# A change to a kernel

A Trainium2 kernel in raw Bass. Each change is traced through the code before it is run; then its result is given, and at the end why.

## The inputs

From the reference program:

~~~python
D_MODEL = 1024
BATCH = 1
SEQ = 256
DEPTH = 4
N_MIXERS = 3
N_SSD = (DEPTH + 2) // 3
N_SC = (DEPTH + 1) // 3
N_NA = DEPTH // 3
SSD_EXPAND = 2
SSD_D_INNER = SSD_EXPAND * D_MODEL
SSD_HEAD_DIM = 64
SSD_HEADS = SSD_D_INNER // SSD_HEAD_DIM
SSD_GROUPS = 8
SSD_STATE = 128
SSD_CONV = 5
SSD_CHUNK = 128
SSD_CONV_DIM = SSD_D_INNER + 2 * SSD_GROUPS * SSD_STATE
SSD_IN_DIM = SSD_D_INNER + SSD_CONV_DIM + 2 * SSD_HEADS
DT_MIN = 1e-3
DT_MAX = 1e-1
SC_CONV = 3
GRID_W = 64
NA_HEADS = 16
NA_HEAD_DIM = D_MODEL // NA_HEADS
NA_WIN_ROWS = 8
NA_WIN_COLS = 16
NA_QCOL_BLOCK = 16
NA_KEY_COLS = NA_QCOL_BLOCK + NA_WIN_COLS
FFN_DIM = 4 * D_MODEL
EPS = 1e-5
kernel_name = 'hybrid_ssd_shortconv_natten_encoder'
~~~

The reference program's inputs, by name, type and shape:

~~~text
x: float32 [1, 256, 1024]
ln_mix_g: float32 [4, 1024]
ln_mix_b: float32 [4, 1024]
ln_ffn_g: float32 [4, 1024]
ln_ffn_b: float32 [4, 1024]
ffn_w_in: float32 [4, 1024, 4096]
ffn_w_out: float32 [4, 4096, 1024]
ssd_w_in: float32 [2, 1024, 6208]
ssd_conv_w: float32 [2, 5, 4096]
ssd_conv_b: float32 [2, 4096]
ssd_dt_bias: float32 [2, 2, 32]
ssd_a_log: float32 [2, 2, 32]
ssd_d: float32 [2, 32]
ssd_norm_w: float32 [2, 2048]
ssd_w_out: float32 [2, 2048, 1024]
sc_w_in: float32 [1, 1024, 3072]
sc_conv_w: float32 [1, 3, 1024]
sc_w_out: float32 [1, 1024, 1024]
na_w_qkv: float32 [1, 1024, 3072]
na_rpb: float32 [1, 16, 15, 31]
na_w_out: float32 [1, 1024, 1024]
~~~

## The kernel

This version passes the check below. Parts that the changes do not touch are left out, as marked.

~~~python
from contextlib import ExitStack
import concourse.bass as bass
from concourse import mybir
F32 = mybir.dt.float32
F32R = mybir.dt.float32r
ALU = mybir.AluOpType
ACT = mybir.ActivationFunctionType
AX = mybir.AxisListType
P = 128
D = 1024
SEQ = 256
NT = SEQ // P
# ... lines 13 to 17 left out
DI = 2 * D
HD = 64
HEADS = DI // HD
G = 8
NST = 128
HPG = HEADS // G
TAPS = 5
CONV_DIM = DI + 2 * G * NST
CT = CONV_DIM // P
GW = DI // G
# ... lines 28 to 31 left out
NAD = D // NAH
# ... lines 33 to 36 left out
KCOLS = 40
# ... lines 38 to 42 left out
COLS = UNIT // KT
RAW = 3
SPLIT = 4
ACTS = 4
# ... lines 47 to 54 stand in the diff
def plan_units(layers):
    units, subs = [], []
    def add(names, kind, j, b):
        names[(kind, b)] = len(units)
        units.append((kind, j, b))
    for i, (kind, j) in enumerate(layers):
# ... lines 61 to 70 stand in the diff
                if g == G - 1:
                    add(names, "z", j, g)
# ... lines 73 to 107 left out
def build(nc, x, ln_mix_g, ln_mix_b, ln_ffn_g, ln_ffn_b, ffn_w_in, ffn_w_out, ssd_w_in, ssd_conv_w,
# ... lines 109 to 129 left out
    with ExitStack() as ctx:
        def sb(name, shape, dt=F32):
            return ctx.enter_context(nc.sbuf_tensor(name, shape, dt))
        def sem(name):
            return ctx.enter_context(nc.semaphore(name))
        raw = sb("raw", [P, RAW, UNIT])
        w_high = sb("w_high", [P, SPLIT, UNIT], F32R)
        w_low = sb("w_low", [P, SPLIT, UNIT], F32R)
        xT = sb("xT", [P, KT, 2, SEQ], F32R)
# ... lines 139 to 145 stand in the diff
        tri_b = sb("ring_b", [P, 3, 512])
        tri_c = sb("ring_c", [P, 3, 512])
# ... lines 148 to 150 left out
        xsT = sb("xsT", [P, 2, 2, SEQ])
        gate = sb("gate", [P, 512])
        sq = sb("square", [P, 512])
        ident = sb("ident", [P, P])
        ones = sb("ones", [P, P])
        prefix = sb("prefix", [P, P])
        suffix = sb("suffix", [P, P])
        ssd_par = sb("ssd_par", [P, n_ssd, TAPS + 2, CT])
        sc_par = sb("sc_par", [P, SC_TAPS, KT])
        dt_bias = sb("dt_bias", [P, n_ssd, 2 * HEADS])
# ... lines 161 to 171 stand in the diff
        half_neg = sb("minus_half", [P, 2])
        att = sb("softmax_stats", [P, 4, 8])
        rows_dram = nc.dram_tensor("cumsum_dram", [n_ssd, 2 * HEADS, SEQ], F32, kind="Internal").ap()
        Y = [[ctx.enter_context(nc.psum_tensor(f"y{t}{n}", [P, 512], F32)) for n in range(2)] for t in range(NT)]
        A = [ctx.enter_context(nc.psum_tensor(f"acc{n}", [P, 512], F32)) for n in range(2)]
        I = [ctx.enter_context(nc.psum_tensor(f"inner{n}", [P, 512], F32)) for n in range(2)]
        raw_landed = [sem(f"raw_landed{n}") for n in range(RAW)]
        x_landed = [sem(f"x_landed{t}") for t in range(NT)]
# ... lines 180 to 182 left out
        e_landed = [sem(f"e_landed{n}") for n in range(2)]
        window_landed = [sem(f"window_landed{n}") for n in range(WINDOW_BUFS)]
        out_stored = sem("out_stored")
        w_high_done, w_low_done, w_used = sem("w_high_done"), sem("w_low_done"), sem("w_used")
# ... lines 187 to 190 left out
        xt_high, xt_low = sem("xt_high"), sem("xt_low")
        op_turned, op_high, op_low = sem("op_turned"), sem("op_high"), sem("op_low")
        relu_done, square_done = sem("relu_done"), sem("square_done")
        dt_biased, dt_exp = sem("dt_biased"), sem("dt_exp")
        a_steps, cs_acc, cs_copied, ncs_done = sem("a_steps"), sem("cs_acc"), sem("cs_copied"), sem("ncs_done")
        cs_turned, cs_rows = sem("cs_turned"), sem("cs_rows")
        pad_filled, first_tap, taps_done = sem("pad_filled"), sem("first_tap"), sem("taps_done")
# ... lines 198 to 204 stand in the diff
        qkv_done = sem("qkv_done")
        s_ready, s_biased, s_max, p_done = sem("s_ready"), sem("s_biased"), sem("s_max"), sem("p_done")
        pt_ready, pt_done, o_ready, o_done = sem("pt_ready"), sem("pt_done"), sem("o_ready"), sem("o_done")
        bias_done, prob_zeroed, p_scale = sem("bias_done"), sem("prob_zeroed"), sem("p_scale")
        act_step, dve_step, pool_step = sem("act_step"), sem("dve_step"), sem("pool_step")
        def f(ap):
            return ap.bitcast(F32)
        def spread(ap, dims):
            return bass.AP(ap.tensor, ap.offset, [list(ap.ap[0])] + dims)
        def views(base):
            return base.rearrange("p (a b) -> p a b", a=2)
        flat = E[:, :, :].rearrange("p a b -> p (a b)")
# ... lines 217 to 221 left out
        score_b = [th[:, n, 0:2 * KEYS] for n in range(2)]
        prob_b = [xsT[:, n, :, :].rearrange("p a b -> p (a b)") for n in range(2)]
# ... lines 224 to 230 stand in the diff
        extra = [names[("fi", HEAD_UNITS - 1)] for kind, _, names in subs if kind == "ffn"]
        acc_of = {u: A[k % 2] for k, u in enumerate(u for u in in_units if u not in extra)}
        acc_of.update({u: Y[0][0] for u in extra})
        inner_of = {}
# ... lines 235 to 240 left out
        def load_parameters(engine, j, landed):
# ... lines 242 to 247 left out
            engine.dma_start(dt_bias[:, j, :], ssd_dt_bias[j:j + 1].rearrange("a b c -> a (b c)")
                             .to_broadcast([P, 2 * HEADS])).then_inc(landed, 16)
            engine.dma_start(a_neg[:, j, :], ssd_a_log[j:j + 1].rearrange("a b c -> a (b c)")
                             .to_broadcast([P, 2 * HEADS])).then_inc(landed, 16)
# ... lines 252 to 260 stand in the diff
                    sp.wait_ge(w_low_done, u - RAW + 1)
                dst = raw[:, u % RAW, 0:k * n].rearrange("p (k n) -> p k n", k=k)
                if len(parts) == 1:
                    src = parts[0][0]
                    sp.dma_start(dst[:, 0:k // 2, :], src[:, 0:k // 2, :]).then_inc(raw_landed[u % RAW], 16)
                    sp.dma_start(dst[:, k // 2:k, :], src[:, k // 2:k, :]).then_inc(raw_landed[u % RAW], 16)
# ... lines 267 to 275 left out
        def _(pool):
# ... lines 277 to 291 left out
            own(nc.gpsimd.affine_select(out=suffix[:, :], in_=ones[:, :], compare_op=ALU.is_ge, fill=0.0,
                                        base=0, pattern=[[-1, P]], channel_multiplier=1))
# ... lines 294 to 296 left out
            head = [0]
            def load_gain_bias(s):
# ... lines 299 to 304 stand in the diff
                for t in range(NT):
                    pool.wait_ge(var_done, 2 * s + t + 1)
                    nc.gpsimd.tensor_tensor(small[:, 2 + t:3 + t], small[:, t:t + 1], half_neg[:, 0:1],
                                            ALU.pow).then_inc(rstd_done, 1)
            for s, (kind, j, names) in enumerate(subs):
                load_gain_bias(s)
                if kind == "ssd":
                    first = group[0]
                    rows = rows_dram[j]
                    pool.wait_ge(rows_stored, 16 * (first // G + 1))
                    def load_decays(g):
# ... lines 316 to 338 stand in the diff
                                                       factors, ALU.mult)
                    def scale_xs(g):
# ... lines 341 to 356 stand in the diff
                        own(nc.gpsimd.tensor_scalar(small[:, 6:8], small[:, 4:6], 1.0 / GW, EPS, ALU.mult, ALU.add))
# ... lines 358 to 376 stand in the diff
                    for n in range(2):
                        ins = nc.gpsimd.memset(prob_b[n], 0.0)
                    ins.then_inc(prob_zeroed, 1)
                    own(nc.gpsimd.memset(win_mask[:, :, :], 0.0))
                    for rho in range(ROWS):
                        v = win_mask[QCOLS * rho:QCOLS * (rho + 1), :, :]
                        for z, c0, c1, sign, base in ((0, 0, 24, 1, -31), (1, 0, KCOLS, 1, -23),
                                                      (0, 0, KCOLS, -1, 46), (1, 16, KCOLS, -1, 38)):
                            part = v[:, z, c0:c1]
                            own(nc.gpsimd.affine_select(out=part, in_=part, compare_op=ALU.is_ge, fill=GONE,
                                                        base=base + sign * c0, pattern=[[sign, c1 - c0]],
                                                        channel_multiplier=sign))
# ... lines 389 to 394 stand in the diff
                            dst = windows[QCOLS * rho:QCOLS * (rho + 1), h % WINDOW_BUFS, :, 0:WINDOW]
                            pool.dma_start(dst, src).then_inc(window_landed[h % WINDOW_BUFS], 16)
# ... lines 397 to 409 left out
        def _(pe):
# ... lines 411 to 417 left out
            def acc_bank(freed_by):
                k = acc_count[0] % 2
                acc_count[0] += 1
                take(("a", k), freed_by)
                return A[k]
            def inner_bank(key, freed_by, ring=(("i", 0), ("i", 1))):
                kind, k = ring[inn_count[0] % len(ring)]
                inn_count[0] += 1
                take((kind, k), freed_by)
                inner_of[key] = {"i": I, "a": A, "y": [Y[t][c] for t in range(NT) for c in range(2)]}[kind][k]
                return inner_of[key]
# ... lines 429 to 459 left out
            def used(mm):
                mm.then_inc(w_used, 1)
# ... lines 462 to 593 left out
            for s, (kind, j, names) in enumerate(subs):
                if kind == "ffn":
                    last = FFN // COLS - 1
                    head_units(s, [names[("fi", b)] for b in range(HEAD_UNITS)])
                    for b in range(HEAD_UNITS, last + 1):
# ... lines 599 to 608 left out
                        if b == MLP_LAG:
                            pe.wait_ge(relu_done, 16 * (s // 2) + HEAD_UNITS)
                        if b >= MLP_LAG:
                            out_unit(s, names[("fo", b - MLP_LAG)], first=(b == MLP_LAG))
                    tail(s, [names[("fo", last + 1 - q)] for q in range(MLP_LAG, 0, -1)])
# ... lines 614 to 620 stand in the diff
                        pe.wait_ge(a_steps, n0 // G + 1)
# ... lines 622 to 632 stand in the diff
                        bank = inner_bank(("cs_rows", j), (cs_rows, n0 // G + 1))
# ... lines 634 to 636 left out
                    def turn_xs(g):
                        m = n0 + g
                        pe.wait_ge(silu_done, silu_count("x", m))
                        bank = inner_bank(("xs", m), (xs_copied, m + 1))
                        for t in range(NT):
                            for c in range(2):
                                mm = nc.tensor.transpose(bank[:, t * GW + c * P:t * GW + (c + 1) * P],
                                                         xsT[:, m % 2, c, t * P:(t + 1) * P], ident[:, :])
                        mm.then_inc(xs_turned, 1)
# ... lines 646 to 670 stand in the diff
                        pe.wait_ge(scaled, m + 1)
                        bank = inner_bank(("op", o), (op_low, o + 1))
                        for c in range(2):
                            for t in range(NT):
# ... lines 675 to 712 stand in the diff
                    n["op"] += G
# ... lines 714 to 809 left out
        def _(act):
# ... lines 811 to 833 left out
            for s, (kind, j, names) in enumerate(subs):
# ... lines 835 to 866 left out
                elif kind == "ssd":
# ... lines 868 to 883 left out
                    def tanh_of(src, scale):
# ... lines 885 to 888 left out
                        nc.scalar.activation(th[:, m % 2, :], src, ACT.Tanh, scale=scale).then_inc(tanh_done, 1)
                    def conv_tanh():
# ... lines 891 to 911 stand in the diff
                        act.wait_ge(gated, m + 1)
                        if m:
                            act.wait_ge(rms_done, m)
                        for t in range(NT):
                            ins = nc.scalar.activation(sq[:, t * GW:(t + 1) * GW], gate[:, t * GW:(t + 1) * GW],
                                                       ACT.Square, accum_out=small[:, 4 + t:5 + t])
                        ins.then_inc(msq_done, 1)
                    def normalise(g):
                        act.wait_ge(rms_done, n0 + g + 1)
                        for t in range(NT):
                            v = gate[:, t * GW:(t + 1) * GW]
                            ins = nc.scalar.activation(v, v, ACT.Copy, scale=small[:, 8 + t:9 + t])
                        ins.then_inc(scaled, 1)
                    def gated_high(g):
                        o = n["op"] + g
                        n["turned"] += 1
                        act.wait_ge(op_turned, n["turned"])
                        dst = operand(o)
                        for c in range(2):
                            ins = nc.scalar.activation(dst[:, c, :], inner_of[("op", o)][:, c * SEQ:(c + 1) * SEQ],
                                                       ACT.Copy, scale=tap(j, TAPS + 1, 2 * g + c))
                        ins.then_inc(op_high, 1)
                    if s == 0:
# ... lines 935 to 937 left out
                        for q in range(n_ssd):
                            ins = nc.scalar.activation(a_neg[:, q, :], a_neg[:, q, :], ACT.Exp)
                        ins.then_inc(a_done, 1)
                        act.wait_ge(par_done, 2 * n_ssd + 1)
# ... lines 942 to 1012 stand in the diff
                    for b in range(5):
                        if b < 4:
# ... lines 1015 to 1017 left out
                            nc.scalar.activation(th[:, b % 2, :], bank[:, :], ACT.Copy).then_inc(sc_c, 1)
# ... lines 1019 to 1095 left out
        def _(dve):
            n = dict.fromkeys(["split", "step", "op", "turned", "grp", "conv", "th", "mlp"], 0)
            V = nc.vector
            def step(ins):
                ins.then_inc(dve_step, 1)
                n["step"] += 1
                return n["step"]
            def after(count):
                dve.wait_ge(dve_step, count)
            def chain(ins):
                after(step(ins))
# ... lines 1107 to 1159 left out
            for s, (kind, j, names) in enumerate(subs):
# ... lines 1161 to 1193 left out
                elif kind == "ssd":
# ... lines 1195 to 1197 left out
                    def time_constants():
# ... lines 1199 to 1209 left out
                        for q in (13, 11, 9, 7, 5, 3):
                            chain(V.scalar_tensor_tensor(out=e, in0=e, scalar=1.0 / q, in1=r2, op0=ALU.add, op1=ALU.mult))
# ... lines 1212 to 1217 stand in the diff
                    def taps(kind, g):
                        c = n["conv"]
# ... lines 1220 to 1235 left out
                    def silu(dst, half_y):
# ... lines 1237 to 1239 left out
                        V.scalar_tensor_tensor(out=dst, in0=th[:, m % 2, :], scalar=1.0, in1=half_y,
                                               op0=ALU.add, op1=ALU.mult).then_inc(silu_done, 1)
                    def gated_low(g):
                        o = n["op"] + g
                        dve.wait_ge(op_high, o + 1)
                        low, high = operand(o)
                        for c in range(2):
                            ins = V.scalar_tensor_tensor(out=low[:, c, :], in0=inner_of[("op", o)][:, c * SEQ:(c + 1) * SEQ],
# ... lines 1248 to 1272 stand in the diff
                    if s == 0:
                        split_to(3)
                        for q in range(n_ssd):
                            dve.wait_ge(par_turned, q + 1)
                            bank = inner_of[("par", q)]
                            V.tensor_scalar(ssd_par[:, q, 0:TAPS + 1, :], bank[:, 0:(TAPS + 1) * CT]
                                            .rearrange("p (a b) -> p a b", b=CT), 0.5, None, ALU.mult).then_inc(par_done, 1)
# ... lines 1280 to 1286 left out
                    def silu_z(g):
                        m = n0 + g
                        bank = result(names[("z", g)])
                        if m >= 3:
                            dve.wait_ge(gated, m - 2)
                        silu(tri_c[:, m % 3, :], bank[:, :])
                    def silu_bc(g, y):
                        m = n0 + g
                        if m >= 2:
                            dve.wait_ge(cb_ready, m - 1)
                        silu(tri_a[:, m % 2, :], y)
                    def silu_x(g, y):
                        m = n0 + g
# ... lines 1300 to 1343 stand in the diff
                elif kind == "conv":
# ... lines 1345 to 1431 left out
~~~

## The check

Each version is built for the chip and then run in the instruction-level simulator with its race detector on. The run must end, and the outputs must be finite and agree with the reference within bounds. A version can fail by a data race, a semaphore race, a deadlock, NaN or inf, wrong values, a read of memory that it has not written, or a refusal by the build. The simulator fills memory that was never written with NaN and refuses most reads of bytes that still belong to an earlier tile.

## Change 1, to the kernel above

~~~diff
--- before.py
+++ after.py
@@ -47,8 +47,9 @@
 HEAD_UNITS = 3
 MLP_LAG = 4
 AHEAD_OF_NORM = {"ffn": (0, 1), "ssd": (2, 3), "conv": (2, 3), "attn": (2, 3)}
-E_HEAD = 768
-E_PART = [(0, 256), (256, 128), (384, 256), (640, 128)]
+E_SIZE = 3072
+E_SLOT = 2 * HPG * SEQ
+TINY = 2.0e-38
 GONE = -3.0e38
 LAYERS = [("ssd", 0), ("conv", 0), ("attn", 0), ("ssd", 1)]
 QKV_ORDER = ("vqk", "qkv")
@@ -61,10 +62,10 @@
         names = {}
         if kind == "ssd":
             for g in range(G + 2):
+                if g == 0:
+                    add(names, "dt", j, 0)
                 if g < G - 1:
                     add(names, "z", j, g)
-                if g == 0:
-                    add(names, "dt", j, 0)
                 if g < G:
                     add(names, "bc", j, g)
                     add(names, "x", j, g)
@@ -139,7 +140,7 @@
         opT = sb("opT", [P, ACTS, 2, 2, SEQ], F32R)
         xs = sb("x_tokens", [P, NT, D])
         gb = sb("ln_gain_bias", [P, 2, D])
-        E = sb("E", [P, 2, HPG * E_HEAD])
+        E = sb("E", [P, 2, E_SIZE])
         ssd_rows = E[0:CT, 0, 0:n_ssd * (TAPS + 2) * P].rearrange("c (j q p) -> c j q p", j=n_ssd, p=P)
         sc_rows = E[0:KT, 1, 0:SC_TAPS * P].rearrange("c (q p) -> c q p", p=P)
         tri_a = sb("ring_a", [P, 3, 512])
@@ -161,11 +162,15 @@
         a_neg = sb("a_neg", [P, n_ssd, 2 * HEADS])
         skip = sb("skip", [P, n_ssd, HEADS])
         dts = sb("dts", [P, NT, 2 * HEADS])
-        dtt = xsT[:, :, :, :].rearrange("p a b c -> p (a b c)")[:, 0:6 * NT * 2 * HEADS].rearrange(
-            "p (q t c) -> p q t c", q=6, t=NT)
+        dtt = xsT[:, :, :, :].rearrange("p a b c -> p (a b c)")[:, 0:8 * NT * 2 * HEADS].rearrange(
+            "p (q t c) -> p q t c", q=8, t=NT)
         cs = sb("cumsum", [P, NT, 2 * HEADS])
         ncs = sb("neg_cumsum", [P, NT, 2 * HEADS])
         csT = sb("cumsum_rows", [2 * HEADS, SEQ])
+        to_end = sb("decay_to_end", [P, NT, HEADS])
+        from_end = sb("decay_from_end", [P, NT, HEADS])
+        apart = sb("directions_apart", [P, NT, HEADS])
+        own_token = sb("own_token", [P, 2, NT, HPG])
         stats = sb("stats", [P, 2, 6])
         mv = sb("mean_var", [P, 2])
         small = sb("small", [P, 16])
@@ -198,7 +203,10 @@
         tanh_done, silu_done = sem("tanh_done"), sem("silu_done")
         xs_turned, xs_copied = sem("xs_turned"), sem("xs_copied")
         xs_scaled, xs_skip = sem("xs_scaled"), sem("xs_skip")
-        e_masked, e_exp, cb_ready, g_done = sem("e_masked"), sem("e_exp"), sem("cb_ready"), sem("g_done")
+        dt_floor, dt_log, ends_done = sem("dt_floor"), sem("dt_log"), sem("ends_done")
+        e_shifted, e_exp, e_joined, cb_ready, g_done = sem("e_shifted"), sem("e_exp"), sem("e_joined"), sem("cb_ready"), sem("g_done")
+        cb_copied, cb_free, own_done = sem("cb_copied"), sem("cb_free"), sem("own_done")
+        off_ready, off_scaled, off_added = sem("off_ready"), sem("off_scaled"), sem("off_added")
         yg_ready, y_added, gated = sem("yg_ready"), sem("y_added"), sem("gated")
         msq_done, rms_done, scaled = sem("msq_done"), sem("rms_done"), sem("scaled")
         sc_c, sc_prod, sc_gated = sem("sc_c"), sem("sc_prod"), sem("sc_gated")
@@ -224,7 +232,15 @@
         probT_b = [conv[:, n, :, :].rearrange("p a b -> p (a b)") for n in range(2)]
         o_b = [gate[:, :], sq[:, :]]
         col0 = (GRID_W - KCOLS, 0)
-        xs_fwd, xs_bwd = tri_a[:, 2, :], tri_b[:, 2, :]
+        xs_end, xs_own = tri_a[:, 2, :], tri_b[:, 2, :]
+        def decay_slot(n):
+            return flat[:, (n % 2) * E_SLOT:(n % 2 + 1) * E_SLOT]
+        e0 = 2 * E_SLOT
+        cross = [flat[:, e0 + n * SEQ:e0 + (n + 1) * SEQ] for n in range(2)]
+        e0 += 2 * SEQ
+        y_off = flat[:, e0:e0 + 512]
+        e0 += 512
+        diag_out = flat[:, e0:e0 + P]
         n_par_dmas = (6, (n_ssd - 1) * 6 + 1)
         out_units = [u for u, (kind, _, _) in enumerate(units) if kind in ("so", "co", "no", "fo")]
         in_units = [u for u in range(len(units)) if u not in out_units]
@@ -252,9 +268,9 @@
             engine.dma_start(skip[:, j, :], ssd_d[j:j + 1].to_broadcast([P, HEADS])).then_inc(landed, 16)
         @block.sync
         def _(sp):
+            for t in range(NT):
+                sp.dma_start(xs[:, t, :], x[0, t * P:(t + 1) * P, :]).then_inc(x_landed[t], 16)
             for u in range(len(units)):
-                if u < NT:
-                    sp.dma_start(xs[:, u, :], x[0, u * P:(u + 1) * P, :]).then_inc(x_landed[u], 16)
                 parts, k, n = weight_parts(u)
                 if u >= RAW:
                     sp.wait_ge(w_high_done, u - RAW + 1)
@@ -299,6 +315,8 @@
                 g_src, b_src = (ln_ffn_g, ln_ffn_b) if s % 2 else (ln_mix_g, ln_mix_b)
                 if s:
                     pool.wait_ge(ln_out, 4 * s)
+                else:
+                    pool.wait_ge(w_used, 2)
                 pool.dma_start(gb[:, 0, :], g_src[s // 2:s // 2 + 1, :].to_broadcast([P, D])).then_inc(gb_landed, 16)
                 pool.dma_start(gb[:, 1, :], b_src[s // 2:s // 2 + 1, :].to_broadcast([P, D])).then_inc(gb_landed, 16)
             def ln_power(s):
@@ -316,23 +334,10 @@
                         n = first + g
                         if n >= 2:
                             pool.wait_ge(yg_ready, n - 1)
-                        slot = E[:, n % 2, :].rearrange("p (h e) -> p h e", h=HPG)
-                        for q, (off, width) in enumerate(E_PART):
-                            back = q in (1, 2)
-                            l0 = P if q == 3 else 0
-                            r0 = (HEADS if back else 0) + g * HPG
-                            src = rows[r0:r0 + HPG, l0:l0 + width]
-                            src = bass.AP(src.tensor, src.offset, [[0, P], [SEQ, HPG], [1, width]])
-                            pool.dma_start(slot[:, :, off:off + width], src).then_inc(e_landed[n % 2], 16)
-                    def mask_decays(g):
-                        n = first + g
-                        pool.wait_ge(e_landed[n % 2], 64 * (n // 2 + 1))
-                        slot = E[:, n % 2, :].rearrange("p (h e) -> p h e", h=HPG)
-                        for q, (off, sign) in enumerate(((0, 1), (256, -1), (384 + P, -1), (640, 1))):
-                            v = slot[:, :, off:off + P]
-                            ins = nc.gpsimd.affine_select(out=v, in_=v, compare_op=ALU.is_ge, fill=GONE, base=0,
-                                                          pattern=[[0, HPG], [sign, P]], channel_multiplier=-sign)
-                        ins.then_inc(e_masked, 1)
+                        for d in range(2):
+                            src = rows[d * HEADS + g * HPG:d * HEADS + (g + 1) * HPG, :]
+                            src = bass.AP(src.tensor, src.offset, [[0, P], [1, HPG * SEQ]])
+                            pool.dma_start(decay_slot(n)[:, d * HPG * SEQ:(d + 1) * HPG * SEQ], src).then_inc(e_landed[n % 2], 16)
                     def times_heads(dst, n, factors):
                         shape = [[GW, NT], [HD, HPG], [1, HD]]
                         return nc.gpsimd.tensor_tensor(spread(dst, shape), spread(tri_b[:, n % 2, :], shape),
@@ -341,16 +346,16 @@
                         n = first + g
                         pool.wait_ge(xs_copied, n + 1)
                         if n:
-                            pool.wait_ge(yg_ready, n)
-                        per_head = [[2 * HEADS, NT], [1, HPG], [0, HD]]
-                        times_heads(xs_fwd, n, spread(dts[:, 0, g * HPG:(g + 1) * HPG], per_head))
-                        c = HEADS + g * HPG
-                        times_heads(xs_bwd, n, spread(dts[:, 0, c:c + HPG], per_head)).then_inc(xs_scaled, 1)
-                    def skip_xs(g):
+                            pool.wait_ge(off_ready, n)
+                        times_heads(xs_end, n, spread(to_end[:, 0, g * HPG:(g + 1) * HPG],
+                                                      [[HEADS, NT], [1, HPG], [0, HD]])).then_inc(xs_scaled, 1)
+                    def own_xs(g):
                         n = first + g
-                        pool.wait_ge(xs_scaled, n + 1)
-                        times_heads(tri_b[:, n % 2, :], n, spread(skip[:, j, g * HPG:(g + 1) * HPG],
-                                                                  [[0, NT], [1, HPG], [0, HD]])).then_inc(xs_skip, 1)
+                        pool.wait_ge(own_done, n + 1)
+                        if n:
+                            pool.wait_ge(off_added, n)
+                        times_heads(xs_own, n, spread(own_token[:, n % 2, 0, :],
+                                                      [[HPG, NT], [1, HPG], [0, HD]])).then_inc(xs_skip, 1)
                     def rms_power(g):
                         n = first + g
                         pool.wait_ge(msq_done, n + 1)
@@ -358,19 +363,13 @@
                         nc.gpsimd.tensor_tensor(small[:, 8:10], small[:, 6:8], half_neg[:, :], ALU.pow).then_inc(rms_done, 1)
                     for g in range(2):
                         load_decays(g)
-                        mask_decays(g)
-                    for g in range(G - 1):
+                    pool.wait_ge(ends_done, first // G + 1)
+                    for g in range(G):
                         scale_xs(g)
-                        if g >= 1:
-                            rms_power(g - 1)
-                            load_decays(g + 1)
-                        skip_xs(g)
-                        if g >= 1:
-                            mask_decays(g + 1)
-                    scale_xs(G - 1)
-                    rms_power(G - 2)
-                    skip_xs(G - 1)
-                    rms_power(G - 1)
+                        own_xs(g)
+                        if g + 2 < G:
+                            load_decays(g + 2)
+                        rms_power(g)
                     group[0] += G
                 if s + 3 < len(subs) and subs[s + 3][0] == "attn":
                     zero = prob_b[0]
@@ -389,6 +388,7 @@
                     def load_window(h):
                         if h >= WINDOW_BUFS:
                             pool.wait_ge(bias_done, h - WINDOW_BUFS + 1)
+                        pool.wait_ge(relu_done, h + 1)
                         for rho in range(ROWS):
                             src = bass.AP(na_rpb.tensor, na_rpb.offset + (h * RPB_R + rho + ROWS) * RPB_C
                                           + WIN_C - 1 + col0[0] - GRID_W + 1, [[1, QCOLS], [8, 2], [1, WINDOW]])
@@ -614,7 +614,7 @@
                 elif kind == "ssd":
                     n0 = n["grp"]
                     n["grp"] += G
-                    head_units(s, [names[("z", 0)], names[("dt", 0)]])
+                    head_units(s, [names[("dt", 0)], names[("z", 0)]])
                     if s == 0:
                         turn_parameters()
                     def cumsum():
@@ -622,11 +622,10 @@
                         bank = inner_bank(("cs", j), (ncs_done, n0 // G + 1))
                         a = dtt[:, 5, :, :]
                         H = HEADS
-                        for t, c, terms in ((0, 0, ((prefix, 0),)), (0, H, ((suffix, 0), (ones, 1))),
-                                            (1, 0, ((ones, 0), (prefix, 1))), (1, H, ((suffix, 1),))):
-                            for i, (m, src) in enumerate(terms):
-                                mm = nc.tensor.matmul(bank[:, t * 2 * H + c:t * 2 * H + c + H], m[:, :], a[:, src, c:c + H],
-                                                      start=(i == 0), stop=(i == len(terms) - 1))
+                        for q, (m, t, c) in enumerate(((prefix, 0, 0), (suffix, 0, H), (prefix, 1, 0), (suffix, 1, H),
+                                                       (ones, 0, 0), (ones, 1, H))):
+                            mm = nc.tensor.matmul(bank[:, q * H:(q + 1) * H], m[:, :], a[:, t, c:c + H],
+                                                  start=True, stop=True)
                         mm.then_inc(cs_acc, 1)
                     def cumsum_rows():
                         pe.wait_ge(cs_copied, n0 // G + 1)
@@ -646,25 +645,31 @@
                     def state_products(g):
                         m = n0 + g
                         pe.wait_ge(silu_done, silu_count("bc", m))
-                        bank = inner_bank(("cb", m), (g_done, m + 1))
+                        bank = inner_bank(("cb", m), (cb_free, m + 1))
                         bc = tri_a[:, m % 2, :]
                         for t in range(NT):
                             mm = nc.tensor.matmul(bank[:, t * SEQ:(t + 1) * SEQ], bc[:, t * P:(t + 1) * P],
                                                   bc[:, SEQ:2 * SEQ], start=True, stop=True)
                         mm.then_inc(cb_ready, 1)
+                    def cross_chunk(g):
+                        m = n0 + g
+                        pe.wait_ge(cb_copied, m + 1)
+                        pe.wait_ge(xs_scaled, m + 1)
+                        bank = inner_bank(("off", m), (off_scaled, m + 1))
+                        for t in range(NT):
+                            mm = nc.tensor.matmul(bank[:, t * GW:(t + 1) * GW], cross[m % 2][:, (1 - t) * P:(2 - t) * P],
+                                                  xs_end[:, (1 - t) * GW:(2 - t) * GW], start=True, stop=True)
+                        mm.then_inc(off_ready, 1)
                     def scan(g):
                         m = n0 + g
                         pe.wait_ge(g_done, m + 1)
-                        pe.wait_ge(xs_scaled, m + 1)
+                        pe.wait_ge(xs_copied, m + 1)
                         bank = inner_bank(("yg", m), (y_added, m + 1))
                         for h in range(HPG):
-                            e = E[:, m % 2, h * E_HEAD:(h + 1) * E_HEAD]
-                            c0, c1 = h * HD, GW + h * HD
-                            for t, terms in ((0, ((0, xs_fwd, c0), (256, xs_bwd, c0), (384, xs_bwd, c1))),
-                                             (1, ((P, xs_fwd, c0), (640, xs_fwd, c1), (384 + P, xs_bwd, c1)))):
-                                for q, (c, v, cv) in enumerate(terms):
-                                    mm = nc.tensor.matmul(bank[:, t * GW + h * HD:t * GW + (h + 1) * HD],
-                                                          e[:, c:c + P], v[:, cv:cv + HD], start=(q == 0), stop=(q == 2))
+                            for t in range(NT):
+                                c = t * GW + h * HD
+                                mm = nc.tensor.matmul(bank[:, c:c + HD], decay_slot(m)[:, h * SEQ + t * P:h * SEQ + (t + 1) * P],
+                                                      tri_b[:, m % 2, c:c + HD], start=True, stop=True)
                         mm.then_inc(yg_ready, 1)
                     def turn_gated(g):
                         m, o = n0 + g, n["op"] + g
@@ -675,38 +680,34 @@
                                 mm = nc.tensor.transpose(bank[:, c * SEQ + t * P:c * SEQ + (t + 1) * P],
                                                          gate[:, t * GW + c * P:t * GW + (c + 1) * P], ident[:, :])
                         mm.then_inc(op_turned, 1)
-                    project(names[("bc", 0)], range(NT))
+                    bank = acc_bank(freed_by("bc"))
+                    features(names[("bc", 0)], bank, range(NT), None, [0])
                     cumsum()
+                    used(features(names[("bc", 0)], bank, range(NT), None, [1]))
                     cumsum_rows()
                     project(names[("x", 0)], range(NT))
-                    for i in range(1, G - 1):
-                        project(names[("z", i)], range(NT))
-                        if i <= 2:
-                            project(names[("bc", i)], range(NT))
+                    for i in range(1, G):
+                        if i < G - 1:
+                            project(names[("z", i)], range(NT))
+                        state_products(i - 1)
                         turn_xs(i - 1)
-                        if i >= 2:
-                            scan(i - 2)
-                        state_products(i - 1)
-                        if i > 2:
-                            project(names[("bc", i)], range(NT))
-                        if i > 2:
-                            turn_gated(i - 2)
+                        project(names[("bc", i)], range(NT))
+                        cross_chunk(i - 1)
+                        scan(i - 1)
                         project(names[("x", i)], range(NT))
-                        if i == 2:
-                            turn_gated(i - 2)
-                        if i >= 2:
-                            out_unit(s, names[("so", i - 2)], first=(i == 2))
-                    project(names[("bc", G - 1)], range(NT))
-                    turn_xs(G - 2)
-                    scan(G - 3)
-                    state_products(G - 2)
-                    project(names[("x", G - 1)], range(NT))
-                    turn_gated(G - 3)
+                        if i < G - 1:
+                            if i >= 2:
+                                out_unit(s, names[("so", i - 2)], first=(i == 2))
+                            turn_gated(i - 1)
                     project(names[("z", G - 1)], range(NT))
-                    scan(G - 2)
+                    turn_gated(G - 2)
+                    state_products(G - 1)
+                    o = n["opu"]
+                    n["opu"] += 1
+                    out_part(s, names[("so", G - 3)], o, False, False, [0])
                     turn_xs(G - 1)
-                    out_unit(s, names[("so", G - 3)], between=lambda: state_products(G - 1))
-                    turn_gated(G - 2)
+                    out_part(s, names[("so", G - 3)], o, False, False, [1]).then_inc(w_used, 1)
+                    cross_chunk(G - 1)
                     scan(G - 1)
                     out_unit(s, names[("so", G - 2)], between=lambda: turn_gated(G - 1))
                     tail(s, [names[("so", G - 1)]])
@@ -891,21 +892,36 @@
                         c = n["conv"] - 1
                         act.wait_ge(taps_done, 2 * (c + 1))
                         tanh_of(conv[:, c % 2, :, :].rearrange("p a b -> p (a b)"), 1.0)
+                    def shift_decays(g):
+                        m = n0 + g
+                        act.wait_ge(e_landed[m % 2], 32 * (m // 2 + 1))
+                        for h in range(HPG):
+                            for t in range(NT):
+                                c = HPG * SEQ + h * SEQ + t * P
+                                e = decay_slot(m)[:, c:c + P]
+                                ins = nc.scalar.activation(e, e, ACT.Identity, bias=apart[:, t, g * HPG + h:g * HPG + h + 1])
+                        ins.then_inc(e_shifted, 1)
                     def decays(g, heads):
                         m = n0 + g
-                        act.wait_ge(e_masked, m + 1)
+                        act.wait_ge(e_joined, m + 1)
                         for h in heads:
-                            for q, (off, width) in enumerate(E_PART):
-                                col = (HEADS if q in (1, 2) else 0) + g * HPG + h
-                                e = E[:, m % 2, h * E_HEAD + off:h * E_HEAD + off + width]
-                                ins = nc.scalar.activation(e, e, ACT.Exp, bias=ncs[:, q // 2, col:col + 1])
+                            for t in range(NT):
+                                e = decay_slot(m)[:, h * SEQ + t * P:h * SEQ + (t + 1) * P]
+                                ins = nc.scalar.activation(e, e, ACT.Exp, bias=ncs[:, t, g * HPG + h:g * HPG + h + 1])
                         ins.then_inc(e_exp, 1)
                     early, late = range(HPG // 2), range(HPG // 2, HPG)
+                    def copy_cross(g):
+                        m = n0 + g
+                        act.wait_ge(cb_ready, m + 1)
+                        if m >= 2:
+                            act.wait_ge(off_ready, m - 1)
+                        nc.scalar.activation(cross[m % 2], inner_of[("cb", m)][:, P:P + SEQ], ACT.Copy).then_inc(cb_copied, 1)
                     def copy_xs(g):
                         m = n0 + g
                         act.wait_ge(xs_turned, m + 1)
                         if m >= 2:
-                            act.wait_ge(gated, m - 1)
+                            act.wait_ge(yg_ready, m - 1)
+                            act.wait_ge(xs_skip, m - 1)
                         nc.scalar.activation(tri_b[:, m % 2, :], inner_of[("xs", m)][:, :], ACT.Copy).then_inc(xs_copied, 1)
                     def squares(g):
                         m = n0 + g
@@ -942,71 +958,55 @@
                     def z_tanh(g):
                         bank = result(names[("z", g)])
                         tanh_of(bank[:, :], 0.5)
-                    z_tanh(0)
                     split_to(names[("dt", 0)] + 3)
                     act.wait_ge(dt_biased, mixer + 1)
                     nc.scalar.activation(dtt[:, 1, :, :], dtt[:, 0, :, :], ACT.Abs).then_inc(act_step, 1)
                     n["step"] += 1
                     act.wait_ge(act_step, n["step"])
                     nc.scalar.activation(dtt[:, 2, :, :], dtt[:, 1, :, :], ACT.Exp, scale=-1.0).then_inc(dt_exp, 1)
+                    act.wait_ge(dt_floor, mixer + 1)
+                    nc.scalar.activation(dtt[:, 6, :, :], dtt[:, 7, :, :], ACT.Ln).then_inc(dt_log, 1)
+                    z_tanh(0)
                     split_to(names[("bc", 0)] + 3)
-                    act.wait_ge(cs_copied, mixer + 1)
-                    nc.scalar.activation(ncs[:, :, :], inner_of[("cs", j)][:, 0:NT * 2 * HEADS]
-                                         .rearrange("p (t c) -> p t c", t=NT), ACT.Copy,
-                                         scale=-1.0).then_inc(ncs_done, 1)
+                    act.wait_ge(ncs_done, mixer + 1)
+                    nc.scalar.activation(to_end[:, :, :], to_end[:, :, :], ACT.Exp)
+                    nc.scalar.activation(from_end[:, :, :].rearrange("p t c -> p (t c)"),
+                                         cs[:, :, :].rearrange("p t c -> p (t c)")[:, HEADS:3 * HEADS],
+                                         ACT.Exp).then_inc(ends_done, 1)
+                    start_conv("bc", 0)
                     act.wait_ge(cs_rows, mixer + 1)
                     act.dma_start(rows_dram[j], csT[:, :]).then_inc(rows_stored, 16)
-                    act.wait_ge(ncs_done, mixer + 1)
-                    for kind_of in ("bc", "x"):
-                        start_conv(kind_of, 0)
+                    conv_tanh()
+                    start_conv("x", 0)
+                    conv_tanh()
+                    shift_decays(0)
+                    for i in range(1, G):
+                        if i < G - 1:
+                            z_tanh(i)
+                        if i == 1:
+                            decays(0, early)
+                            decays(0, late)
+                        copy_cross(i - 1)
+                        copy_xs(i - 1)
+                        shift_decays(i)
+                        start_conv("bc", i)
                         conv_tanh()
-                    for i in range(1, G - 1):
-                        z_tanh(i)
-                        if i > 2:
-                            copy_xs(i - 1)
-                            squares(i - 2)
-                            split_to(names[("bc", i)] + 3)
-                            normalise(i - 2)
-                        start_conv("bc", i)
-                        if i > 2:
-                            gated_high(i - 2)
-                        else:
-                            copy_xs(i - 1)
-                        if i <= 2:
-                            decays(i - 1, early)
-                        if i == 2:
-                            decays(1, late)
+                        squares(i - 1)
+                        decays(i, early)
+                        normalise(i - 1)
+                        start_conv("x", i)
+                        decays(i, late)
                         conv_tanh()
-                        if i == 2:
-                            squares(0)
-                            normalise(0)
-                            gated_high(0)
-                        start_conv("x", i)
-                        if i == 1:
-                            decays(0, late)
-                        if i > 1:
-                            decays(i, early)
-                        conv_tanh()
-                        if i > 1:
-                            decays(i, late)
-                    start_conv("bc", G - 1)
-                    copy_xs(G - 2)
-                    conv_tanh()
-                    squares(G - 3)
-                    normalise(G - 3)
-                    start_conv("x", G - 1)
-                    gated_high(G - 3)
-                    conv_tanh()
-                    decays(G - 1, early)
-                    z_tanh(G - 1)
-                    decays(G - 1, late)
+                        split_to(names[("x", i)] + 4)
+                        if i == G - 1:
+                            z_tanh(G - 1)
+                        gated_high(i - 1)
+                    copy_cross(G - 1)
                     copy_xs(G - 1)
-                    squares(G - 2)
-                    normalise(G - 2)
-                    gated_high(G - 2)
-                    split_to(names[("so", G - 1)] + 2)
+                    split_to(names[("so", G - 1)] + 1)
                     squares(G - 1)
                     normalise(G - 1)
+                    split_to(names[("so", G - 1)] + 2)
                     gated_high(G - 1)
                     n["op"] += G
                 elif kind == "conv":
@@ -1212,6 +1212,7 @@
                         chain(V.scalar_tensor_tensor(out=e, in0=e, scalar=1.0, in1=r, op0=ALU.add, op1=ALU.mult))
                         chain(V.tensor_scalar(w1, v, 0.0, None, ALU.max))
                         chain(V.scalar_tensor_tensor(out=dts[:, :, :], in0=e, scalar=2.0, in1=w1, op0=ALU.mult, op1=ALU.add))
+                        V.tensor_scalar(dtt[:, 7, :, :], dts[:, :, :], TINY, None, ALU.max).then_inc(dt_floor, 1)
                         V.scalar_tensor_tensor(out=a, in0=dts[:, :, :], scalar=-1.0,
                                                in1=spread(a_neg[:, j, :], [[0, NT], [1, cols]]),
                                                op0=ALU.mult, op1=ALU.mult).then_inc(a_steps, 1)
@@ -1248,25 +1249,54 @@
                                                          scalar=tap(j, TAPS + 1, 2 * g + c), in1=high[:, c, :],
                                                          op0=ALU.mult, op1=ALU.subtract)
                         ins.then_inc(op_low, 1)
+                    def join_decays(g):
+                        m = n0 + g
+                        dve.wait_ge(e_shifted, m + 1)
+                        e = decay_slot(m).rearrange("p (d b l) -> p d b l", d=2, l=P)
+                        V.copy_predicated(e[:, 0, :, :], spread(suffix[:, :].bitcast(mybir.dt.uint32), [[0, 2 * HPG], [1, P]]),
+                                          e[:, 1, :, :]).then_inc(e_joined, 1)
                     def decayed_products(g):
                         m = n0 + g
+                        bank = inner_of[("cb", m)]
                         dve.wait_ge(cb_ready, m + 1)
                         dve.wait_ge(e_exp, 2 * (m + 1))
-                        slot = E[:, m % 2, :].rearrange("p (h e) -> p h e", h=HPG)
-                        for q, (off, width) in enumerate(E_PART):
-                            l0 = (q // 2) * SEQ + (P if q == 3 else 0)
-                            v = slot[:, :, off:off + width]
-                            ins = V.tensor_tensor(v, v, spread(inner_of[("cb", m)][:, l0:l0 + width],
-                                                               [[0, HPG], [1, width]]), ALU.mult)
-                        ins.then_inc(g_done, 1)
+                        v = decay_slot(m)[:, 0:HPG * SEQ].rearrange("p (h t l) -> p h t l", h=HPG, t=NT)
+                        V.tensor_tensor(v, v, spread(bank[:, 0:1], [[0, HPG], [SEQ + P, NT], [1, P]]), ALU.mult).then_inc(g_done, 1)
+                        dve.wait_ge(cb_copied, m + 1)
+                        for t in range(NT):
+                            after(n["step"])
+                            c = t * (SEQ + P)
+                            ins = V.scalar_tensor_tensor(out=diag_out, in0=bank[:, c:c + P], scalar=1.0, in1=ident[:, :],
+                                                         op0=ALU.mult, op1=ALU.mult, accum_out=small[:, 10 + t:11 + t])
+                            if t == 0:
+                                step(ins)
+                        ins.then_inc(cb_free, 1)
+                        dve.wait_ge(cb_free, m + 1)
+                        if m >= 2:
+                            dve.wait_ge(xs_skip, m - 1)
+                        for t in range(NT):
+                            ins = V.scalar_tensor_tensor(out=own_token[:, m % 2, t, :], in0=dts[:, t, g * HPG:(g + 1) * HPG],
+                                                         scalar=small[:, 10 + t:11 + t], in1=skip[:, j, g * HPG:(g + 1) * HPG],
+                                                         op0=ALU.mult, op1=ALU.add)
+                        ins.then_inc(own_done, 1)
+                    def add_cross(g):
+                        m = n0 + g
+                        dve.wait_ge(off_ready, m + 1)
+                        shape = [[GW, NT], [HD, HPG], [1, HD]]
+                        V.tensor_tensor(spread(y_off, shape), spread(inner_of[("off", m)][:, 0:1], shape),
+                                        spread(from_end[:, 0, g * HPG:g * HPG + 1], [[HEADS, NT], [1, HPG], [0, HD]]),
+                                        ALU.mult).then_inc(off_scaled, 1)
+                        dve.wait_ge(off_scaled, m + 1)
+                        dve.wait_ge(xs_skip, m + 1)
+                        V.tensor_tensor(y_off, y_off, xs_own, ALU.add).then_inc(off_added, 1)
                     def gate_scan(g):
                         m = n0 + g
-                        dve.wait_ge(xs_skip, m + 1)
                         if g:
                             dve.wait_ge(op_turned, n["turned"] + 1)
                             n["turned"] += 1
+                        dve.wait_ge(off_added, m + 1)
                         dve.wait_ge(yg_ready, m + 1)
-                        V.tensor_tensor(gate[:, :], tri_b[:, m % 2, :], inner_of[("yg", m)][:, :], ALU.add).then_inc(y_added, 1)
+                        V.tensor_tensor(gate[:, :], y_off, inner_of[("yg", m)][:, :], ALU.add).then_inc(y_added, 1)
                         dve.wait_ge(y_added, m + 1)
                         V.scalar_tensor_tensor(out=gate[:, :], in0=gate[:, :], scalar=0.5, in1=tri_c[:, m % 3, :],
                                                op0=ALU.mult, op1=ALU.mult).then_inc(gated, 1)
@@ -1300,44 +1330,44 @@
                         if m >= 2:
                             dve.wait_ge(xs_turned, m - 1)
                         silu(xsT[:, m % 2, :, :].rearrange("p a b -> p (a b)"), y)
+                    time_constants()
                     silu_z(0)
-                    time_constants()
                     split_to(names[("bc", 0)] + 3)
                     dve.wait_ge(cs_acc, mixer + 1)
-                    V.tensor_copy(cs[:, :, :], inner_of[("cs", j)][:, 0:NT * 2 * HEADS]
-                                  .rearrange("p (t c) -> p t c", t=NT)).then_inc(cs_copied, 1)
+                    sums = inner_of[("cs", j)]
+                    V.tensor_copy(cs[:, :, :], sums[:, 0:NT * 2 * HEADS].rearrange("p (t c) -> p t c", t=NT)).then_inc(cs_copied, 1)
+                    dve.wait_ge(dt_log, mixer + 1)
+                    chain(V.tensor_tensor(ncs[:, :, :], dtt[:, 6, :, :], sums[:, 0:NT * 2 * HEADS]
+                                          .rearrange("p (t c) -> p t c", t=NT), ALU.subtract))
+                    chain(V.tensor_tensor(apart[:, :, :], ncs[:, :, HEADS:2 * HEADS], ncs[:, :, 0:HEADS], ALU.subtract))
+                    V.tensor_tensor(to_end[:, :, :], spread(ncs[:, 0, 0:1], [[3 * HEADS, NT], [1, HEADS]]),
+                                    sums[:, NT * 2 * HEADS:NT * 3 * HEADS].rearrange("p (t c) -> p t c", t=NT),
+                                    ALU.add).then_inc(ncs_done, 1)
                     dve.wait_ge(cs_turned, mixer + 1)
                     V.tensor_copy(csT[:, :], inner_of[("cs_rows", j)][0:2 * HEADS, 0:SEQ]).then_inc(cs_rows, 1)
                     silu_bc(0, taps("bc", 0))
                     silu_x(0, taps("x", 0))
-                    for i in range(1, G - 1):
-                        silu_z(i)
-                        if i > 2:
-                            gate_scan(i - 2)
-                            decayed_products(i - 1)
+                    dve.wait_ge(ends_done, mixer + 1)
+                    join_decays(0)
+                    for i in range(1, G):
+                        if i < G - 1:
+                            silu_z(i)
+                        decayed_products(i - 1)
+                        join_decays(i)
+                        add_cross(i - 1)
                         y = taps("bc", i)
-                        if i > 2:
-                            gated_low(i - 2)
+                        gate_scan(i - 1)
                         silu_bc(i, y)
-                        if i == 2:
-                            gate_scan(0)
-                            decayed_products(1)
-                            gated_low(0)
                         silu_x(i, taps("x", i))
-                        if i == 1:
-                            decayed_products(0)
-                    silu_bc(G - 1, taps("bc", G - 1))
-                    gate_scan(G - 3)
-                    decayed_products(G - 2)
-                    y = taps("x", G - 1)
-                    gated_low(G - 3)
-                    silu_x(G - 1, y)
-                    silu_z(G - 1)
-                    gate_scan(G - 2)
+                        split_to(names[("x", i)] + 4)
+                        if i == G - 1:
+                            silu_z(G - 1)
+                        gated_low(i - 1)
                     decayed_products(G - 1)
-                    gated_low(G - 2)
+                    split_to(names[("so", G - 1)] + 1)
+                    add_cross(G - 1)
+                    gate_scan(G - 1)
                     split_to(names[("so", G - 1)] + 2)
-                    gate_scan(G - 1)
                     gated_low(G - 1)
                     n["op"] += G
                     n["turned"] += 1
~~~

### Trace

1. The hunks, in order.
- Constants: `E_SIZE = 3072`, `E_SLOT = 2048`, `TINY`.
- `plan_units`: unit "dt" now precedes "z" 0.
- `E` is `[P, 2, 3072]`, as before (4·768).
- `dtt` grows to 8 planes; new `to_end`, `from_end`, `apart`, `own_token`.
- New semaphores; `e_masked` goes.
- `xs_end`, `xs_own`, `decay_slot`, `cross`, `y_off`, `diag_out` as views of `tri_a`, `tri_b`, `flat`.
- SP loads both `xs` tiles first.
- Pool: `w_used >= 2` before the first gain load; two decay DMAs per group; `mask_decays` goes; `scale_xs`, `own_xs`; new loop; `relu_done` wait in `load_window`.
- PE: six single cumsum matmuls, `cross_chunk`, a single-term `scan`, new order.
- ACT: `shift_decays`, `decays`, `copy_cross`, Ln, two Exp, new order.
- DVE: `dt_floor`, `join_decays`, new `decayed_products`, `add_cross`, `ncs`/`apart`/`to_end`, new order.

2. Space. `flat` holds 6144 floats. Slots take 0..4096, `cross` 4096..4608, `y_off` 4608..5120, `diag_out` 5120..5248: inside. `dtt` needs 8·2·64 = 1024 floats and `xsT` has 2·2·256 = 1024. Cumsum output is 6·32 = 192 columns of one bank. Fourteen semaphores net are added; the full count is in lines left out, against the 256 per core that the Trainium skill, "Trainium Kernel Development and Optimization", states.

3. Decay counts. `load_decays` gives 2·16 = 32 per use of a slot; `shift_decays` waits `32 * (m // 2 + 1)`: m=0→32, m=2→64, m=15→256 on `e_landed[1]` after eight uses. Reload of slot n waits `yg_ready >= n - 1`, which is `scan(n-2)`, the last reader. `e_exp` gets two increments per group, matching `2 * (m + 1)`.

4. Does the pool loop stall? At g=0: `scale_xs(0)` needs `xs_copied >= 1`, `own_xs(0)` needs `own_done >= 1`, `load_decays(2)` needs `yg_ready >= 1`, `rms_power(0)` needs `msq_done >= 1`. PE at i=1 issues `cross_chunk(0)` (needs `xs_scaled`, given before any of the later waits) and `scan(0)` (needs `g_done`, first in `decayed_products(0)`). ACT at i=1 runs `shift_decays(1)` on a slot loaded in the prologue, `squares(0)` after `gate_scan(0)`, `decays(1)` after `join_decays(1)`. At i=2 `shift_decays(2)` needs only `scan(0)`. The chain advances.

5. `relu_done >= h + 1` in `load_window`: two MLP sublayers precede attention and the printed `16 * (s // 2) + HEAD_UNITS` puts the count at 32, above any h+1 ≤ 16. It is met at once.

6. `xs_own` and `xs_end`. `own_xs(n)` waits `off_added >= n`, the add that read `xs_own`. `scale_xs(n)` waits `off_ready >= n`, the matmul that read `xs_end`. `copy_xs(m)` waits `yg_ready`, `xs_skip >= m-1`; pool's `scale_xs(m-2)` read was consumed by `cross_chunk(m-2)`, which precedes `scan(m-2)` in matmul order. These close.

7. `y_off` rewrite. `add_cross(m)` writes it after `gate_scan(m-1)` read it; DVE itself waited `y_added >= m` there. Closed by that line.

8. `cs` and `ncs`. ACT's `from_end` Exp reads `cs`, written by the `cs_copied` copy. ACT waits `ncs_done`; before it DVE's `chain` waits completion of the later `ncs` instruction on the same in-order queue. `to_end` reads `ncs` after both chains. In the second layer `dve.wait_ge(ends_done, mixer + 1)` of layer one covers the rewrites.

9. `dtt[:, 7]` and `dtt[:, 6]` alias `xsT[:, 1]`. Ln reads plane 7 and writes 6; DVE waits `dt_log`, and `chain` completes its read of plane 6 before `silu_x(1)` overwrites. Plane 5 is read by `cumsum`, covered by `cs_acc`.

10. `small[:, 10:12]`. Two accumulating instructions share `diag_out`; `after(n["step"])` separates them, and `dve.wait_ge(cb_free, m + 1)` precedes the pointer-scalar read. The next group's rewrite follows DVE waits on later increments (`off_scaled`, `y_added`).

11. `ssd_rows` and `sc_rows` alias `E`. `sc_rows` is `flat[3072:...]`, inside slot 1. `load_decays` waits `rows_stored`, which follows `cumsum_rows`, issued after `turn_parameters` on PE. The body of `turn_parameters` is left out.

12. Values. For partition s, column l: forward half is `cs_f[l]`, backward half gets `+ apart[s]`; with bias `ncs_f[s]` the backward entry is `cs_b[l] - cs_b[s] + ln dt_b[s]`. `suffix` is 1 where s ≥ l, so the diagonal takes the backward term; `own_token` adds `dt_f·diag(CB) + D`. `cross = bank[:, 128:384]`: first half is B chunk 0 by C chunk 1, used for t=1 with `xs_end` chunk 0 and `to_end[0] = ncs_f + total_f`; `ncs` stride 96 gives backward columns for t=1. `from_end` reads `cs` flat 32:96, backward for t=0, forward for t=1. All exponents selected are at most ln dt. The arithmetic agrees. `copy_predicated` operands all start at partition 0 in SBUF; whether the builder accepts these views the Trainium skill does not say.

13. The "cb" bank now has readers on two engines. ACT `copy_cross(m)` waits `cb_ready >= m+1` (and `off_ready`), then reads `bank[:, 128:384]`. DVE `decayed_products(m)` waits `cb_ready >= m+1` and `e_exp >= 2(m+1)`, then reads `spread(bank[:, 0:1], ...)`, columns 0:128 and 384:512, all 128 partitions. Is there an order between them? `dve.wait_ge(cb_copied, m + 1)` stands after that `tensor_tensor`, so it guards only the diagonal reads. `e_exp` comes from `decays(m)`, which ACT issues before `copy_cross(m)`: at i=1 the order is `decays(0, late)`, `copy_cross(0)`; later `decays(i)` is in trip i and `copy_cross(i)` in trip i+1. So `e_exp` does not imply the copy is finished. Conversely `copy_cross` does not wait `g_done`; `off_ready >= m-1` concerns group m-2. At m=0 both are released by the same events, the end of `decays(0, late)` and `cb_ready = 1`. The Trainium skill, "PSUM — Partial Sum Buffer", states that two engines on one bank and quadrant collide, ScalarE read against VectorE read included, even at disjoint columns. The question ends in a bank conflict, unordered in every group.

14. The "cs" bank: ACT's old read of it is removed, leaving DVE alone, freed by `ncs_done`. The "off" bank is read by DVE only, freed by `off_scaled`.

15. Weighing. Counts, space and arithmetic close; no stall was found. The one open fault is the unordered ACT and DVE reads of the "cb" bank, first met at group 0 of the first SSD layer. Both are reads, so a detector that flags only writes could let it through; a build refusal of the new DVE forms is a lesser possibility. The forecast is a PSUM bank conflict.

Verdict before the run: it fails with a data race (chance of passing: 33 in 100).

### Result

The version failed with a data race.

~~~text
PsumBankConflict: PSUM bank conflict (core 0): DVE READ(inner1) and the earlier Activation READ(inner1) both use PSUM bank 7, partitions 0-31, and nothing orders them: the earlier instruction is Activation instruction #53 and engine DVE is only synchronized with Activation instructions through #52.
Prior Instruction I-12572 : ACT Activation wait:S[cb_ready]>=1 out=[dt.float32@E_set+4096:[[6144, 128], [1, 256]]] in=[dt.float32@inner1_set+128:[[512, 128], [1, 256]], 0, 1, 0] func=ActivationFunctionType.Copy  update:S[cb_copied]++1
Current Instruction I-14957 : DVE TensorTensor wait:S[e_exp]>=2 out=[dt.float32@E_set:[[6144, 128], [1, 1024]]] in=[dt.float32@E_set:[[6144, 128], [1, 1024]], dt.float32@inner1_set:[[512, 128], [0, 4], [384, 2], [1, 128]]] op=AluOpType.mult  update:S[g_done]++1
~~~

## Trying a fix

Step 13 found this fault: Activation #53 is `copy_cross(0)` reading inner1, DVE being synchronized only through #52, the last `decays(0, late)` activation behind `e_exp`. The repair must place `cb_copied` before the product; the DVE wait already exists, one instruction too late.

~~~diff
--- before.py
+++ after.py
@@ -1261,7 +1261,7 @@
                         dve.wait_ge(cb_ready, m + 1)
                         dve.wait_ge(e_exp, 2 * (m + 1))
+                        dve.wait_ge(cb_copied, m + 1)
                         v = decay_slot(m)[:, 0:HPG * SEQ].rearrange("p (h t l) -> p h t l", h=HPG, t=NT)
                         V.tensor_tensor(v, v, spread(bank[:, 0:1], [[0, HPG], [SEQ + P, NT], [1, P]]), ALU.mult).then_inc(g_done, 1)
-                        dve.wait_ge(cb_copied, m + 1)
                         for t in range(NT):
                             after(n["step"])
~~~

Every DVE read of the "cb" bank now follows the ACT copy of that group. The copy needs `cb_ready` and `off_ready` of group m-2, never this group's `g_done`, so the earlier wait closes no cycle. No count or space total changes. The "op" bank already orders its ACT reads before the DVE reads through `op_high`. The remaining risk is a second fault that the conflict at group 0 hid, in the reordered loops or in left-out lines. Chance of passing: 68 in 100.

The patched version passed the check.

The run confirms that ordering the two readers ends the conflict and that no second fault stops the check; the patched version was not run on a chip. The patch cures: the existing `cb_copied` wait now precedes the multiply. It gives up only the overlap of multiply and copy, which a shared bank and quadrant forbid. The word "must" in the try is too strong: a `g_done` wait in `copy_cross` would also order the two reads, untested here.

## Why change 1 failed

The rule is in the Trainium skill, "PSUM — Partial Sum Buffer": two engines must not use one bank and 32-partition quadrant at once, read against read and disjoint columns included. By that page, reads that overlap on a chip raise `PSUM_COLLISION` and mostly return wrong data (not run on a chip).

The kernel before the change had no `copy_cross`; among the printed lines only DVE read that bank, and PE reused it after `g_done`.

The trace in hindsight. Step 13 decided it.

Step 2 is false in "Fourteen semaphores net are added": the new names number 3 + 5 + 3 + 3 = 14, three of which (`e_exp`, `cb_ready`, `g_done`) existed, and `e_masked` goes, so 11 are new and the net is 10.

Step 4 is false in "`shift_decays(2)` needs only `scan(0)`": on Pool `load_decays(2)` stands after `own_xs(0)`, which also waits for `own_done`. `decayed_products(0)` gives that count, so the chain still advances.

The first result settles step 15's doubts: the detector flags read against read on a bank, and the build accepted the new DVE forms, `copy_predicated` included. The patched version passed, so the check found no further fault in the counts, aliases and values. Step 8's last sentence holds for ACT's read of `cs` but not for `ncs`: `decays` reads `ncs` as its bias after `ends_done`, and it is DVE's `e_exp` wait in `decayed_products` that covers that rewrite.

Step 5's count of 32 was inferred from a wait constant, the `relu_done` increments being left out. Its "met at once" does not follow either: `load_window` is defined in the block under `subs[s + 3][0] == "attn"`, three sublayers before attention, so a call made there (the calls are left out) comes before the second MLP and may have to wait. Step 11 rested on the unprinted `turn_parameters`.

To carry over. When a change gives a PSUM bank and quadrant a second engine that reads or writes it, check that each pair of accesses by the two engines is ordered, by a semaphore wait or through a chain of them, in either direction. Waiting on the producing matmul, or reading disjoint columns, does not separate the two.
